# A change to a kernel

A Trainium2 kernel in raw Bass. Each change is traced through the code before it is run; then its result is given, and at the end why.

## The inputs

From the reference program:

~~~python
D_MODEL = 1024
BATCH = 1
SEQ = 1024
DEPTH = 1
HEAD_DIM = 64
A_HEADS = 8
B_HEADS = 8
IDX_HEADS = 8
IDX_DIM = 64
DILATED_PATTERNS = ((128, 1), (512, 4), (2048, 16))
TOPK_MAX = 256
D_A = A_HEADS * HEAD_DIM
D_B = B_HEADS * HEAD_DIM
D_FF = ((8 * D_MODEL + 767) // 768) * 256
ROPE_THETA = 10000.0
RMS_EPS = 1e-6
BLOCK = 128
ATTN_SCALE = HEAD_DIM ** -0.5
IDX_SCALE = (IDX_DIM ** -0.5) * (IDX_HEADS ** -0.5)
IN_SPLITS = (D_A, D_A, D_A, D_B, HEAD_DIM, HEAD_DIM, IDX_HEADS * IDX_DIM, IDX_DIM, IDX_HEADS, D_MODEL, D_MODEL)
IN_OFFSETS = tuple(int(o) for o in np.cumsum(IN_SPLITS)[:-1])
D_IN = int(sum(IN_SPLITS))
MLA_HEADS = 4
MLA_NOPE = 128
MLA_ROPE = 64
MLA_V = 128
Q_LORA = D_MODEL // 4
KV_LORA = D_MODEL // 8
MLA_QK = MLA_NOPE + MLA_ROPE
MLA_WIDTH = MLA_HEADS * MLA_V
DIFF_HEADS = 4
DIFF_D = 64
DIFF_V = 2 * DIFF_D
DIFF_QK_WIDTH = DIFF_HEADS * 2 * DIFF_D
DIFF_WIDTH = DIFF_HEADS * DIFF_V
MIX_WIDTH = MLA_WIDTH + DIFF_WIDTH
D_FF_2 = 4 * D_MODEL
def setup_inputs(seed=0):
    out = dict(first_inputs(seed))
    for name, value in second_inputs(seed + 1).items():
        if name != "x":
            out[name + "_2"] = value
    return out
def setup_inputs(seed=0):
    import zlib
    import numpy as np
    out = dict(_drawn_inputs(seed))
    spreads = {}
    factors = {'norm_mix': 4.861,
     'norm_ffn': 2.951,
     'attn_norm_w_2': 2.816,
     'q_a_norm_w_2': 8.0,
     'kv_a_norm_w_2': 8.0,
     'mla_q_norm_w_2': 8.0,
     'mla_k_norm_w_2': 8.0,
     'diff_q_norm_w_2': 5.674,
     'diff_k_norm_w_2': 6.226,
     'diff_out_norm_w_2': 41.178,
     'mlp_norm_w_2': 9.195}
    for name, (base, spread) in spreads.items():
        noise = np.random.default_rng([zlib.crc32(name.encode()), seed]).standard_normal(out[name].shape)
        drawn = base * np.exp(spread * noise) if base else spread * noise
        out[name] = __import__('jax').numpy.asarray(drawn.astype(out[name].dtype))
    for name, factor in factors.items():
        out[name] = (out[name] * factor).astype(out[name].dtype)
    return out
~~~

## The kernel

This version passes the check below. Parts that the changes do not touch are left out, as marked.

~~~python
from contextlib import ExitStack
import math
import numpy as np
import concourse.bass as bass
from concourse import mybir
F32 = mybir.dt.float32
F32R = mybir.dt.float32r
I32 = mybir.dt.int32
ACT = mybir.ActivationFunctionType
ALU = mybir.AluOpType
AX = mybir.AxisListType
P = 128
T = 1024
D = 1024
QT = T // P
DC = D // P
HALF = 512
CH = P * DC
HD = 64
# ... lines 20 to 23 left out
ATTN_SCALE = HD ** -0.5
# ... lines 25 to 59 left out
    def mark(self, *key, by=1):
        self.count += by
        self.known[key] = self.count
        return self.sem, by
    def at(self, *key):
        return self.sem, self.known.get(key, 1) if self.known is not None else 1
# ... lines 66 to 75 left out
def _emit(nc, ctx, known, a):
    base0 = (nc.sbuf_base + 63) // 64 * 64
    def at(name, offset, shape, dt=F32):
        return nc.alloc_sbuf_tensor_at(name, shape, dt, offset=base0 + offset)
    K = 1024
    G1, G2, WB, M0, X0, R0 = 0, 64 * K, 128 * K, 152 * K, 152 * K + 7424, 184 * K + 7424
    g1h, g1l = at("g1_hi", G1, [P, DC, T], F32R), at("g1_lo", G1 + 32 * K, [P, DC, T], F32R)
    g2h, g2l = at("g2_hi", G2, [P, DC, T], F32R), at("g2_lo", G2 + 32 * K, [P, DC, T], F32R)
    w_raw = [at(f"w_raw{s}", WB + 4 * K * s, [P, CH]) for s in range(2)]
    w_hi = [at(f"w_hi{s}", WB + 8 * K + 4 * K * s, [P, CH], F32R) for s in range(2)]
# ... lines 86 to 92 stand in the diff
    eps_c = at("eps_c", M0 + 6400, [P, 1])
    lam_v = at("lam_v", M0 + 6464, [HD, 8])
    lam_e = at("lam_e", M0 + 6528, [P, 4])
    mn, mnp = at("mn", M0 + 6592, [P, 8]), at("mn_part", M0 + 6624, [P, 8])
    sm = at("sm", M0 + 6656, [P, 8])
    rc = at("rc", M0 + 6720, [P, 8])
    wiT = at("wiT", M0 + 6848, [P, QT, 8])
    tab = at("tab", M0 + 7104, [HD, 4])
    edge, above = at("edge", M0 + 7168, [P, QT]), at("above", M0 + 7200, [P, QT])
    flip, spare = at("flip", M0 + 7232, [P, QT], I32), at("spare", M0 + 7264, [P, QT])
    xres = at("x_res", X0, [P, DC, T])
    ya = at("y_a", X0, [P, 4, T])
    yb = at("y_b", X0 + 16 * K, [P, 4, T])
# ... lines 106 to 132 left out
    tabf, tabh = at("tab_full", M0 + 7296, [HD, 8]), at("tab_hi", M0 + 7328, [HD, 8], F32R)
# ... lines 134 to 155 left out
    cqf = [at(f"cqf{s}", X0 + o * K, [P, T]) for s, o in enumerate((12, 20, 24))]
    sqc = [at(f"sq_c{s}", o, [P, T]) for s, o in enumerate((X0 + 16 * K, R0, G2))]
    clh = [at(f"cl_hi{s}", o * K, [P, T], F32R) for s, o in enumerate((32, 92, 100))]
    cll = [at(f"cl_lo{s}", o * K, [P, T], F32R) for s, o in enumerate((40, 96, 104))]
    rkv = at("r_kv", G1 + 48 * K, [P, T])
    cos2, sin2, turned = at("cos_2", G2 + 44 * K, [P, T]), at("sin_2", G2 + 48 * K, [P, T]), at("cos_part", G2 + 60 * K, [P, T])
    swapped = [at(f"sin_part{s}", G2 + o * K, [P, T]) for s, o in enumerate((24, 8))]
    krz, uqz = at("kr_z", G2 + 52 * K, [P, T]), [at(f"uq_z{p}", G2 + (16 + 4 * p) * K, [P, T]) for p in range(2)]
    krb = at("kr_b", X0 + 28 * K, [P, T])
    mqr = [at(f"mqr{p}", X0 + o * K, [P, T]) for p, o in enumerate((20, 24))]
    def by_head(name, first, later, dt=F32):
        bufs = [at(f"{name}_{n}", o, [P, T], dt) for n, o in enumerate((first, later))]
        return [bufs[h > 0] for h in range(4)]
    sqn, mrt = by_head("sqn", G2 + 44 * K, G1 + 52 * K), by_head("mrt", G2 + 48 * K, G1 + 8 * K)
# ... lines 170 to 175 stand in the diff
        return [bufs[n] for n in (0, 1, 0, 2)]
    HI_Q, LO_Q, HI_K, LO_K = (64, 16, 100), (68, 20, 92), (72, 24, 104), (76, 28, 96)
# ... lines 178 to 180 left out
    rq, rk, rkl, rkz = ([at(f"{name}{s}", G2 + (28 * s + o) * K, [P, T], dt) for s in range(2)] for name, o, dt in (
        ("q_rope_hl", 16, F32R), ("k_rope_hh", 20, F32R), ("k_rope_lo", 24, F32R), ("k_rope", 24, F32)))
    mvb = [at(f"mv{s}", G2 + 56 * K + 4 * K * s, [P, QT, P]) for s in range(2)]
# ... lines 184 to 186 left out
    B_AT = {B11: G2, T1: G2 + 8 * K, B21: G2 + 16 * K, T2: G2 + 24 * K, B22: G1, T4: G1 + 8 * K, T3: G1 + 16 * K}
# ... lines 188 to 210 left out
    def sig(name):
        return Signal(ctx.enter_context(nc.semaphore(name)), known.setdefault(name, {}))
    w_in_dma = [sig(f"w_loaded{s}") for s in range(2)]
    s_whi, s_wlo = sig("w_hi_done"), sig("w_lo_done")
    s_big = sig("big_done")
    s_rel = sig("big_released")
    s_arel = sig("big_read_act")
# ... lines 218 to 246 left out
    s_gt, s_sg = sig("gate_scaled"), sig("gate_done")
    s_mg, s_mgh, s_mgl = sig("merged"), sig("merged_hi"), sig("merged_lo")
# ... lines 249 to 254 stand in the diff
    s_ur = [[sig(f"up_weights_loaded{s}{t}") for t in range(2)] for s in range(2)]
    s_as, s_ah, s_al = sig("weight_sum"), sig("weight_block_hi"), sig("weight_block_lo")
# ... lines 257 to 343 left out
        stage = "lin" if name == "va0" else "rope"
# ... lines 345 to 405 left out
    def attend(units, filler, late, before=None):
# ... lines 407 to 468 left out
    filler, late = {}, {}
# ... lines 470 to 475 left out
    late[3], late[5] = [("lamp",)], [("lam",)]
# ... lines 477 to 485 left out
    for tiles, after in zip(batches[1:], ranks[1:]):
# ... lines 487 to 526 left out
    add("dv0")
    add("dnorm", "dk", 0)
    add("v_t", "dv0")
# ... lines 530 to 535 stand in the diff
            27: [("uqr",)],
            28: [("mh", 0), ("mn0", "k", 0)],
            29: [("ksum", 0), ("v_t", "mv0"), ("mn0", "q", 0)],
# ... lines 539 to 542 left out
    carry = attend_pairs([(s, ti) for h in range(4) for s in d_steps[h] for ti in range(2)], filler, early, late)
# ... lines 544 to 549 left out
    early, late = {}, {}
    late[2] = [("dsq", "do", 2)]
    early[4] = [("donorm", 2)]
    late[4] = [("dsq", "do", 3)]
    early[6] = [("donorm", 3)]
    for h in range(3):
        u = 8 * h
        late[u] = [("mh", h + 1)]
        late[u + 1] = [("v_t", f"mv{h + 1}"), ("mn0", "q", h + 1)]
        early[u + 3] = [("mn1", "q", h + 1), ("mn2", "q", h + 1)]
# ... lines 560 to 565 stand in the diff
    carry = attend_pairs([(s, ti) for h in range(4) for s in m_steps[h] for ti in range(2)], {}, early, late)
    last_product(carry)
    add("y2split", 3)
    for j in range(DC):
        add("out2", j)
    add("ss", "mlp2")
# ... lines 572 to 577 left out
    for n in reversed([n for n, x in enumerate(S) if x[0] == "donorm" or (x[0] == "dnorm" and x[2])]):
        S.insert(apply_at(n, *S[n]), ("apply", *S[n]))
    def chunk_of(stage, x):
        if stage in ("rope", "lin"):
            return x[0]
        if stage in ("kiwi", "kbvb", "uqr"):
# ... lines 584 to 588 left out
        if stage in ("up", "mh", "out"):
# ... lines 590 to 595 left out
        elif stage in ("mlp1", "mlp2"):
# ... lines 597 to 688 left out
    def nb_of(key):
        return nb["f"] if key == "attn2" else nb["x" if key == "mix" else "r"]
# ... lines 691 to 697 left out
    def out_norm(h):
        return (sqy, rty) if h < 2 else (sqo, rto)
    def ss_of(key):
        return nb_of(key)["ss"]
# ... lines 702 to 728 left out
    def _(pe):
# ... lines 730 to 760 left out
        def passes(out, m, slot, terms, first=0, last=None):
            total = 3 * len(terms)
            for p in range(first, total if last is None else last):
                col, hi, lo, ready = terms[p // 3]
                if ready is not None and p % 3 == 0:
                    pe.wait_ge(*ready)
# ... lines 767 to 771 left out
        def weight_job(name, key, m, terms, by=s_rel, end=True):
# ... lines 773 to 783 left out
        def chunk_terms(xh, xl, n=DC, k0=0, ready=None, col=0):
            return [(col + P * k, xh[:, k0 + k, :], xl[:, k0 + k, :], ready(k) if ready else None) for k in range(n)]
        def full_product(key, by, terms, ready=None):
            out = take(key, by)
            for n, (w, x) in enumerate(terms):
                if ready is not None and n == len(terms) - 1:
                    pe.wait_ge(*ready)
                for h in range(2):
                    ins = pe.matmul(out[:, HALF * h:HALF * h + HALF], w, x[:, HALF * h:HALF * h + HALF],
                                    start=n == 0, stop=n == len(terms) - 1)
            ins.then_inc(*s_big.mark(*key))
        def sum_of_squares(key):
            pe.wait_ge(*s_ss.at(key, DC - 2))
            full_product(("ss", key), s_arel, [(ones[:, :], ss_of(key)[:, :]), (ones[:, :], nb_of(key)["sq"][(DC - 1) % 2][:, :])],
                         ready=s_sq.at(key, DC - 1))
        def to_tokens(name, src, r0, m, ready, per_bank):
            pe.wait_ge(*ready)
            for b in range(QT // per_bank):
                if tn[0] >= 2:
                    pe.wait_ge(s_te.sem, tn[0] - 1)
# ... lines 804 to 810 left out
        pe.wait_ge(*s_mm.at("ones"))
# ... lines 812 to 817 left out
        for stage, *x in S:
            if stage == "biasrow":
                pe.wait_ge(*s_dv.at("onehot"))
                pe.wait_ge(*s_mm.at("tabr"))
                for q in range(2):
                    out = take(("br", q), s_arel)
                    for b in range(2):
                        ins = pe.matmul(out[0:8, HALF * b:HALF * b + HALF], tabr[:, :],
                                        ohr[:, T * q + HALF * b:T * q + HALF * b + HALF], start=True, stop=True)
                    ins.then_inc(*s_big.mark("br", q))
            elif stage == "lam":
                pe.wait_ge(*s_mm.at("lamp"))
                out = take(("lam",), s_arel)
                pe.matmul(out[:, 0:2], ones[0:HD, :], lam_v[:, 4:6], start=True, stop=True).then_inc(*s_big.mark("lam"))
            elif stage == "xin":
                j, = x
                pe.wait_ge(*s_xl[j].at("xin", j))
                if j >= 3:
                    pe.wait_ge(*s_nl.at("mix", j - 3))
                if j % 3 == 2:
# ... lines 838 to 841 left out
            elif stage == "ss":
# ... lines 843 to 845 left out
                        sum_of_squares(key)
                    continue
                if key in ("q_a", "kv_a"):
                    parts = (0, 1) if key == "q_a" else (2,)
                    for n in parts:
                        pe.wait_ge(*s_sq.at("c", n))
                    full_product(("ss", key), s_arel, [(ones[:, :], sqc[n][:, :]) for n in parts])
                    continue
                pe.wait_ge(*(s_ssd if key == "attn2" else s_ss).at(key, DC - 1))
                full_product(("ss", key), s_rel if key == "attn2" else s_arel, [(ones[:, :], ss_of(key)[:, :])])
            elif stage in ("rope", "lin"):
                name, = x
                norm = "mix" if name[:2] in ("qi", "va", "qa", "ka", "qb") else "attn2"
                gh, gl = (g1h, g1l) if norm == "mix" else (g2h, g2l)
                first = name in ("qi0", "dv0")
                weight_job(name, (name,), P, chunk_terms(gh, gl, ready=(lambda k: s_nl.at(norm, k)) if first else None),
                           by=s_arel if stage == "rope" else s_rel)
            elif stage == "ahead":
                weave(x[0])
            elif stage == "begin":
                name = weights_at(stage, x)
                gh, gl = (g2h, g2l) if x[0] == "krope" or (x[0] == "lin" and name[0] in "dc") else (g1h, g1l)
                job.update(name=name, key=(name,), m=P, terms=chunk_terms(gh, gl), done=0, bank=None,
                           by=s_rel if gh is g2h or name[:2] == "va" else s_arel)
            elif stage in ("kiwi", "kbvb"):
                weight_job(stage, (stage,), HD + 8 if stage == "kiwi" else P, chunk_terms(g1h, g1l), by=s_arel)
# ... lines 872 to 877 left out
            elif stage == "v_t":
                name, = x
                src = vf if name[0] == "v" else (dvf if name[0] == "d" else mvf[int(name[2])])
                ready = s_rel.at("mh", int(name[2]), "v") if name[0] == "m" else s_rel.at(name)
                if name == "dv0":
                    ready = s_hn.at("dv0")
# ... lines 884 to 1008 left out
            elif stage in BLOCKED:
# ... lines 1010 to 1032 left out
                for q in range(7):
                    pe.wait_ge(*s_blo.at(out_stage, q))
                    if q == 4:
                        pe.wait_ge(*s_arel.at("ss", key))
# ... lines 1037 to 1051 left out
                for gi, (f0, fn) in enumerate(groups1 if one else groups2):
# ... lines 1053 to 1056 left out
                    if gi == 3 and not one:
                        s_big.count = b1
                        for j in range(DC):
                            pe.wait_ge(s_wlo.sem, w1 + j + 1)
                            pe.wait_ge(*(s_rel.at(stage, j - 2) if j >= 2 else s_rel.at(stage, "part", gi - 1, DC - 2 + j)))
                            ready = (lambda k: s_xlo.at(stage, f0 + k)) if j == 0 else None
                            passes(big[(p0 + j) % 2], P, (w1 + j) % 2, chunk_terms(gh, gl, fn, ready=ready)).then_inc(*s_big.mark(stage, j))
# ... lines 1064 to 1068 left out
                    with pe.Fori(0, DC // 2, 1) as i:
                        for u in range(2):
# ... lines 1071 to 1074 left out
                            ready = (lambda k: s_xlo.at(stage, f0 + k)) if u == 0 else (lambda k: None)
                            passes(big[(p0 + u) % 2], P, (w1 + u) % 2, chunk_terms(gh, gl, fn, ready=ready)).then_inc(s_big.sem, 1)
# ... lines 1077 to 1087 left out
            elif stage in ("mlp1", "mlp2"):
# ... lines 1089 to 1094 left out
                for gi, (f0, fn) in enumerate(groups):
# ... lines 1096 to 1112 left out
                    with pe.Fori(0, n_down // 2, 1) as i:
                        for u in range(2):
                            pe.wait_ge(s_wlo.sem, i * 2 + (w1 + u + 1))
                            pe.wait_ge(s_rel.sem, i * 2 + (r1 + u - 1))
                            ready = (lambda k: (s_mgl.sem, a1 + k + 1) if k >= fn - 2 else None) if u == 0 else (lambda k: None)
                            passes(big[(p0 + u) % 2], P, (w1 + u) % 2, chunk_terms(g1h, g1l, fn, ready=ready)).then_inc(s_big.sem, 1)
# ... lines 1119 to 1128 left out
            elif stage == "dnorm":
                which, h = x
                pe.wait_ge(*s_msq.at(which, h))
                sq, _ = head_norm(which, h)
                full_product(("dnorm", which, h), s_arel, [(blocks[:, :], sq[:, :])])
            elif stage == "donorm":
                h, = x
                pe.wait_ge(*s_msq.at("do", h))
                full_product(("donorm", h), s_arel, [(ones[:, :], out_norm(h)[0][:, :])])
            elif stage == "uqr":
                terms = lambda pr: [(2 * P * k + P * pr, clh[k][:, :], cll[k][:, :], s_nl.at("c", k)) for k in range(2)]
                for pr in range(2):
                    weight_job("uqr", ("uqr", pr), P, terms(pr), end=pr == 1)
            elif stage == "mh":
# ... lines 1143 to 1145 left out
                weight_job(f"mh{h}", ("mh", h, "q"), P, q, end=False)
                weight_job(f"mh{h}", ("mh", h, "k"), P, kv(0), end=False)
# ... lines 1148 to 1155 stand in the diff
        pt_log = []
        def split(w):
# ... lines 1158 to 1163 left out
            act.activation(w_hi[w % 2][:, 0:n], w_raw[w % 2][:, 0:n], ACT.Copy).then_inc(*s_whi.mark(w))
        def norm(key, j, xj, ready, gain, dest, free=(), scale=1.0):
            act.wait_ge(*ready)
# ... lines 1167 to 1171 left out
            for part in ("square", "hi") if last else ("hi", "square"):
                if part == "hi" and dest is not None:
                    act.activation(dest, xj, ACT.Copy, scale=gains[:, g:g + 1]).then_inc(*s_nh.mark(key, j))
                if part == "square":
                    if j >= 2:
                        act.wait_ge(*(s_ssd if key == "attn2" else s_ss).at(key, j - 2))
                    act.activation(n["sq"][j % 2][:, :], xj, ACT.Square, scale=scale).then_inc(*s_sq.mark(key, j))
        def weight_hi(stage, q, n):
# ... lines 1180 to 1187 left out
            act.activation(ah[q][:, :], az[q][:, :] if src is None else src, ACT.Copy).then_inc(*s_ah.mark(stage, q, n))
        def read_bank(key, dest, width, free=()):
# ... lines 1190 to 1195 left out
            act.activation(dest, src, ACT.Copy).then_inc(*s_te.mark(*key))
            tn[0] += 1
        def root(key, mean, dest, free=(), final=None):
# ... lines 1199 to 1205 left out
            act.activation(dest, big[pair[key]][:, :], ACT.Ln, scale=mean, bias=eps_c[:, :]).then_inc(*s_arel.mark(*key))
            act.wait_ge(*s_arel.at(*key))
# ... lines 1208 to 1211 left out
        def take_out(key, rows):
# ... lines 1213 to 1218 left out
            act.activation(zb[0:rows, :], big[pair[key]][0:rows, :], ACT.Copy).then_inc(*s_arel.mark(*key))
            swap_log.append(key)
        exps, scales = [], []
        def scale_next():
# ... lines 1223 to 1225 left out
            for lane, i, m in lanes(st, 0):
                p, c = st["prob"][0][n % 2][:, lane, 0:keys(st, i)], 4 * (n % 2) + 2 * lane
                act.activation(p, p, ACT.Copy, scale=rc[:, c:c + 1]).then_inc(*s_nrm.mark(s, lane))
        def exp_next():
            if exps:
                key, ready, p, c = exps.pop(0)
                act.wait_ge(*s_rel.at(*ready))
                act.activation(p, p, ACT.Exp, scale=-1.0, bias=mn[:, c:c + 1], accum_out=sm[:, c:c + 1]).then_inc(*s_ex.mark(*key))
        act.wait_ge(*s_mm.at("ones"))
        for stage, *x in S:
# ... lines 1236 to 1247 left out
            if stage == "gate":
# ... lines 1249 to 1255 left out
                act.activation(gst(j)[:, :], big[pair[(name,)]][:, :], ACT.Copy).then_inc(*s_arel.mark(name))
            if stage == "iparts":
# ... lines 1258 to 1261 left out
                for m in range(2):
                    r = slice(HD * m, HD * m + HD)
                    act.activation(qst[c % 2][m][r, :], qab[c % 2][r, :], ACT.Copy).then_inc(*s_ih.mark(c, m))
            elif stage == "kparts":
                act.wait_ge(*s_dup.at("kiwi"))
                act.activation(kih[:, :], kib[:, :], ACT.Copy).then_inc(*s_ih.mark("k"))
            elif stage == "biasrow":
                for q in range(2):
                    act.wait_ge(*s_big.at("br", q))
                    act.activation(brow[:, T * q:T * q + T], big[pair[("br", q)]][0:8, :], ACT.Copy).then_inc(*s_arel.mark("br", q))
            elif stage == "lam":
                act.wait_ge(*s_big.at("lam"))
                act.activation(lam_e[:, 0:2], big[pair[("lam",)]][:, 0:2], ACT.Exp).then_inc(*s_arel.mark("lam"))
# ... lines 1275 to 1281 left out
            elif stage == "ss" and x[0] == "attn2":
                t, u = nb["r"]["sq"]
                act.wait_ge(*s_rel.at("ss", "attn2"))
                act.activation(u[:, :], t[:, :], ACT.Ln, scale=1 / D, bias=eps_c[:, :]).then_inc(*s_arel.mark("ln", "attn2"))
                act.wait_ge(*s_arel.at("ln", "attn2"))
                act.activation(u[:, :], u[:, :], ACT.Exp, scale=-0.5).then_inc(*s_r.mark("ss", "attn2"))
# ... lines 1288 to 1303 left out
            elif stage == "idx":
                c, = x
                for hh in range(2):
                    for i in range(2, QT):
# ... lines 1308 to 1312 left out
                        act.activation(rel[rn[0] % 2][:, 0:n], big[pair[key]][:, 0:n], ACT.Relu).then_inc(*s_arel.mark(*key))
# ... lines 1314 to 1398 left out
            elif stage in BLOCKED:
# ... lines 1400 to 1407 left out
                def read(m, q, dest, scale=1.0):
                    act.wait_ge(s_st.sem, st0 + 7 * m + q + 1)
                    act.activation(dest, tbank[q][:, :], ACT.Copy, scale=scale).then_inc(*s_ar.mark(stage, m, q))
                def act_hi(gi, k):
# ... lines 1412 to 1414 left out
                    act.activation(gh[:, k, :], gl[:, k, :].bitcast(F32), ACT.Copy).then_inc(*s_mgh.mark(stage, f))
                for m in range(NJ):
# ... lines 1417 to 1422 left out
                    else:
                        act.wait_ge(*s_r.at("ss", "ffn" if one else "mlp2"))
                    read(m, 0, crow[1][:, 0:HALF])
                    read(m, 1, crow[1][:, HALF:T], -1.0)
                    if m == 0:
                        act.wait_ge(*s_bf.at(out_stage, T4))
                        act.activation(bh[T4][:, :, :], bz[T4][:, :, :], ACT.Copy).then_inc(*s_bh.mark(out_stage, T4))
# ... lines 1430 to 1432 left out
                        act.activation(bh[T3][:, :, :], bz[T3][:, :, :], ACT.Copy).then_inc(*s_bh.mark(out_stage, T3))
# ... lines 1434 to 1478 left out
            elif stage in ("mlp1", "mlp2"):
# ... lines 1480 to 1482 left out
                for gi, (f0, fn) in enumerate(groups1 if one else groups2):
# ... lines 1484 to 1492 left out
                    with act.Fori(0, n_up // 2, 1) as i:
                        for u in range(2):
# ... lines 1495 to 1497 left out
                            act.activation(w_hi[sl][:, :], w_raw[sl][:, :], ACT.Copy).then_inc(s_whi.sem, 1)
# ... lines 1499 to 1501 left out
                            elif one:
                                act.wait_ge(s_rel.sem, i * 2 + (r0 + 2))
                                act.activation(g1h[:, i, :], tact[:, :], ACT.Copy).then_inc(s_mgh.sem, 1)
                            else:
                                act.wait_ge(s_dv.sem, i * 2 + (v0 + u + 1))
                                act.activation(g1h[:, i * 2 + u, :], tact[:, :], ACT.Copy).then_inc(s_mgh.sem, 1)
# ... lines 1508 to 1517 left out
                    else:
                        l1 = [w_in_dma[s].base("before", w1) for s in range(2)]
                        s_whi.count += DC
                        with act.Fori(0, DC // 2, 1) as i:
                            for u in range(2):
# ... lines 1523 to 1525 left out
                                act.activation(w_hi[sl][:, :], w_raw[sl][:, :], ACT.Copy).then_inc(s_whi.sem, 1)
            elif stage == "dsq" and x[0] != "do":
                which, h = x
                z = (dqb if which == "dq" else dkb)[h % 2]
                sq, _ = head_norm(which, h)
# ... lines 1531 to 1533 left out
                elif h >= 2:
                    act.wait_ge(*s_big.at("donorm", h - 2))
                act.activation(sq[:, :], z[:, :], ACT.Square).then_inc(*s_msq.mark(which, h))
            elif stage == "dsq":
                _, h = x
                act.wait_ge(*s_oe.at(d_steps[h][-1]))
                if h == 3:
                    act.wait_ge(*s_big.at("donorm", 2))
                elif h < 2:
                    act.wait_ge(*s_big.at("dnorm", "dk", h + 1))
                act.activation(out_norm(h)[0][:, :], yd[:, h, :], ACT.Square).then_inc(*s_msq.mark("do", h))
# ... lines 1545 to 1554 left out
            elif stage == "mn0":
# ... lines 1556 to 1558 left out
                sqz, mrz = norm_bufs(which, h)
                if n == 1:
                    act.wait_ge(*s_big.at("ss", "q_a"))
                elif n:
                    act.wait_ge(*s_big.at("mn", *mnorms[n - 1]))
# ... lines 1564 to 1567 left out
                        act.wait_ge(*s_hn.at("mk", h - 1))
                    act.activation(mrt[h][r, :], mqr[h // 2][r, :], ACT.Square)
                else:
# ... lines 1571 to 1576 stand in the diff
                if which == "q":
                    r = slice(HD * (h % 2), HD * (h % 2) + HD)
                    ins = act.activation(rq[h % 2][r, :], qrt[h][r, :], ACT.Copy)
                else:
                    ins = act.activation(rk[h % 2][:, :], rkz[h % 2][:, :], ACT.Copy)
                ins.then_inc(*s_mhi.mark(which, "rope", h))
                act.wait_ge(*s_hn.at(f"m{which}", h))
                hi, z = (qnh, qz) if which == "q" else (knh, kz)
                act.activation(hi[h][:, :], z[h][:, :], ACT.Copy).then_inc(*s_mhi.mark(which, h))
            elif stage == "mn2":
                which, h = x
                n = mnorms.index((which, h))
                root(("mn", which, h), 1 / MLA_QK, norm_bufs(which, h)[1][:, :],
                     [s_hn.at(*(("m" + mnorms[n - 1][0], mnorms[n - 1][1])))] if n > 1 else [])
            if stage == "cnorm":
# ... lines 1592 to 1595 left out
                act.activation(clh[n][:, :], cqf[n][:, :], ACT.Copy, scale=gains[:, g:g + 1]).then_inc(*s_nh.mark("c", n))
                if n == 1:
                    act.wait_ge(*s_rel.at(*final_score(d_steps[2][-1])))
                act.activation(sqc[n][:, :], cqf[n][:, :], ACT.Square).then_inc(*s_sq.mark("c", n))
    @block.vector
    def _(dve):
# ... lines 1602 to 1606 left out
        def rope(key, z, rows, ready):
# ... lines 1608 to 1615 left out
            dve.wait_ge(*ready)
            dve.tensor_tensor(rot1[0:rows, :], z[0:rows, :], cosr[0:rows, :], ALU.mult).then_inc(*s_cos.mark(*key))
        def norm_lo(key, j, xj, gain, hi, lo):
            g = GAINS[gain][0] + j
            dve.wait_ge(*s_nh.at(key, j))
            dve.scalar_tensor_tensor(out=lo, in0=xj, scalar=gains[:, g:g + 1], in1=hi.bitcast(F32), op0=ALU.mult,
                                     op1=ALU.subtract).then_inc(*s_nl.mark(key, j))
        def block_operands(stage, key, j):
            jj = j % 4
            gain = lambda at_j: gains[:, GAINS[key][0] + at_j:GAINS[key][0] + at_j + 1]
            def half_lo(q, at_j, part):
                dve.wait_ge(*s_bh.at(stage, q, at_j % 4))
                dve.scalar_tensor_tensor(out=bl[q][:, at_j % 4, :], in0=xres[:, at_j, part], scalar=gain(at_j),
                                         in1=bh[q][:, at_j % 4, :].bitcast(F32), op0=ALU.mult,
                                         op1=ALU.subtract).then_inc(*s_blo.mark(stage, q))
            if j < 4:
                dve.tensor_tensor(bz[T1][:, jj, :], xres[:, j, 0:HALF], xres[:, j, HALF:T],
                                  ALU.subtract).then_inc(*s_bf.mark(stage, T1, jj))
                half_lo(B11, j, slice(0, HALF))
            else:
# ... lines 1636 to 1640 left out
                dve.tensor_tensor(bl[T1][:, jj, :], bz[T1][:, jj, :], bh[T1][:, jj, :].bitcast(F32),
                                  ALU.subtract).then_inc(*s_blo.mark(stage, T1))
                half_lo(B21, j, slice(0, HALF))
            if j == DC - 1:
                for n in range(4):
                    half_lo(B22, 4 + n, slice(HALF, T))
                for q, at_j in ((T4, 4), (T3, 0)):
                    for n in range(4):
                        dve.scalar_tensor_tensor(out=bz[q][:, n, :], in0=xres[:, at_j + n, 0:HALF], scalar=gain(at_j + n),
                                                 in1=bz[T2][:, n, :], op0=ALU.mult,
                                                 op1=ALU.subtract).then_inc(*s_bf.mark(stage, q))
        def sum_squares_2(j):
            sq, total = nb_of("attn2")["sq"][j % 2][:, :], ss_of("attn2")[:, :]
            dve.wait_ge(*s_sq.at("attn2", j))
            if j == 0:
                dve.tensor_copy(total, sq).then_inc(*s_ssd.mark("attn2", j))
            else:
                dve.wait_ge(*s_ssd.at("attn2", j - 1))
                dve.tensor_tensor(total, total, sq, ALU.add).then_inc(*s_ssd.mark("attn2", j))
# ... lines 1660 to 1664 left out
        def out_copied(j):
            dve.wait_ge(*s_big.at("yout", j))
            if j >= 2:
                dve.wait_ge(*s_out[j % 2].at(j - 2))
# ... lines 1669 to 1675 stand in the diff
                dve.wait_ge(*s_cst[3].at())
                g = GAINS["dout"][0]
                step(dve.tensor_scalar(gains[:, g:g + 1], gains[:, g:g + 1], 1.0 - LAM_INIT, None, ALU.mult), "gain")
                g, ga, gb = (GAINS[n][0] for n in ("both", "final", "attn2"))
                step(dve.tensor_tensor(gains[:, g:g + DC], gains[:, ga:ga + DC], gains[:, gb:gb + DC], ALU.mult), "gains")
                dve.tensor_tensor(lam_v[:, 4:6], lam_v[:, 0:4:2], lam_v[:, 1:4:2], ALU.mult).then_inc(*s_mm.mark("lamp"))
            elif stage == "biasrow":
                dve.wait_ge(*s_cst[0].at())
                dve.wait_ge(*s_mm.at("ones"))
                step(dve.tensor_copy(ohr[:, :], oh[:, :]), "onehot")
                for n in range(4):
                    ins = dve.tensor_scalar(tabf[:, 2 * n:2 * n + 2], ones[0:HD, 0:2], tab[:, n:n + 1], 1.0 / ATTN_SCALE, ALU.mult, ALU.mult)
                step(ins, "tf")
                step(dve.tensor_copy(tabh[:, :], tabf[:, :]), "th")
                dve.tensor_copy(tabr[0:32, :], tabf[0:32, :])
                dve.tensor_tensor(tabr[32:HD, :], tabf[32:HD, :], tabh[32:HD, :].bitcast(F32),
                                  ALU.subtract).then_inc(*s_mm.mark("tabr"))
            elif stage == "lam":
                dve.wait_ge(*s_arel.at("lam"))
                dve.scalar_tensor_tensor(out=lam_e[:, 2:3], in0=lam_e[:, 1:2], scalar=LAM_INIT, in1=lam_e[:, 0:1],
                                         op0=ALU.subtract, op1=ALU.subtract).then_inc(*s_fin.mark("lam"))
# ... lines 1697 to 1713 left out
            elif stage == "ss":
                key, = x
                t, u = nb["r"]["sq"]
                if key == "final":
                    dve.wait_ge(*s_r.at("ss", key))
                    step(dve.tensor_tensor(t[:, :], r_fin[:, :], r_fin[:, :], ALU.mult), "r_fin squared")
                elif key == "attn2":
                    dve.wait_ge(*s_big.at("ss", key))
                    dve.tensor_tensor(t[:, :], big[pair[("ss", key)]][:, :], t[:, :], ALU.mult).then_inc(*s_rel.mark("ss", key))
                    dve.wait_ge(*s_r.at("ss", key))
                    step(dve.tensor_tensor(r_rep[:, :], r_fin[:, :], u[:, :], ALU.mult), "r of both")
                else:
                    dve.wait_ge(*s_r.at("ss", key))
# ... lines 1727 to 1760 left out
            elif stage == "cnorm":
# ... lines 1762 to 1764 left out
                dve.scalar_tensor_tensor(out=cll[n][:, :], in0=cqf[n][:, :], scalar=gains[:, g:g + 1], in1=clh[n][:, :].bitcast(F32),
                                         op0=ALU.mult, op1=ALU.subtract).then_inc(*s_nl.mark("c", n))
# ... lines 1767 to 1786 left out
            elif stage == "idx":
                c, = x
                dve.wait_ge(*s_te.at("t", "wi", 0))
                for hh in range(2):
                    for i in range(2, QT):
# ... lines 1792 to 1796 left out
                        dve.wait_ge(*s_arel.at(*key))
# ... lines 1798 to 1803 left out
            elif stage == "iparts":
                c, = x
                for m in range(2):
                    r = slice(HD * m, HD * m + HD)
                    dve.wait_ge(*s_ih.at(c, m))
                    dve.tensor_tensor(qil[c % 2][r, :], qab[c % 2][r, :], qst[c % 2][m][r, :].bitcast(F32),
                                      ALU.subtract).then_inc(*s_il.mark(c, m))
            elif stage == "kparts":
                dve.wait_ge(*s_ih.at("k"))
                dve.tensor_tensor(kil[:, :], kib[:, :], kih[:, :].bitcast(F32), ALU.subtract).then_inc(*s_il.mark("k"))
# ... lines 1814 to 1948 left out
            elif stage in ("ysplit", "y2split"):
                for j in x or range(DC):
                    if stage == "y2split":
                        src, hi, lo, key = (ym[:, j, :] if j < 4 else yd[:, j - 4, :]), g1h[:, j, :], g1l[:, j, :], ("y2", j)
                    else:
                        src, hi, lo, key = (ya[:, j, :] if j < 4 else yb[:, j - 4, :]), g2h[:, j, :], g2l[:, j, :], (j,)
# ... lines 1955 to 1976 left out
            elif stage in BLOCKED:
# ... lines 1978 to 1983 left out
                def block_lo(q):
                    dve.wait_ge(*(s_bh.at(out_stage, q, 3) if q == T2 else s_bh.at(out_stage, q)))
                    dve.wait_ge(*s_bf.at(out_stage, T3))
                    dve.tensor_tensor(bl[q][:, :, :], bz[q][:, :, :], bh[q][:, :, :].bitcast(F32),
                                      ALU.subtract).then_inc(*s_blo.mark(out_stage, q))
# ... lines 1989 to 1996 left out
                def act_lo(gi, k):
# ... lines 1998 to 2000 left out
                    dve.tensor_tensor(gl[:, k, :], gl[:, k, :].bitcast(F32), gh[:, k, :].bitcast(F32),
                                      ALU.subtract).then_inc(*s_xlo.mark(stage, f))
# ... lines 2003 to 2117 left out
            elif stage == "x1":
# ... lines 2119 to 2121 left out
                dve.wait_ge(*s_sq.at("attn2", j))
                dve.scalar_tensor_tensor(out=xj, in0=xj, scalar=gains[:, gcol:gcol + 1], in1=r_fin[:, :], op0=ALU.mult,
                                         op1=ALU.mult).then_inc(*s_hn.mark("x1", j))
            elif stage == "apply" or (stage == "dnorm" and not x[1]):
# ... lines 2126 to 2131 left out
                else:
                    h, = x
                    key, gain, z, out = ("donorm", h), "dout", yd[:, h, :], ("do", h)
                rt = head_norm(which, h)[1] if stage == "dnorm" else out_norm(h)[1]
# ... lines 2136 to 2139 left out
            elif stage == "ksum" or (stage == "mn0" and x != ["k", 0]):
                which, h = x if stage == "mn0" else ("k", 0)
                r = slice(HD * (h % 2), HD * (h % 2) + HD)
                rows = r if which == "q" else slice(0, HD)
# ... lines 2144 to 2149 stand in the diff
                g = GAINS[f"m{which}_r"][0]
                mrz = norm_bufs(which, h)[1]
# ... lines 2152 to 2164 left out
            elif stage == "mn3" and x[0] == "k":
                h = x[1]
                dve.wait_ge(*s_mhi.at("k", "rope", h))
                dve.tensor_tensor(rkl[h % 2][:, :], rkz[h % 2][:, :], rk[h % 2][:, :].bitcast(F32), ALU.subtract).then_inc(*s_mlk.mark("k", h))
                dve.wait_ge(*s_mhi.at("k", h))
                dve.tensor_tensor(knl[h][:, :], kz[h][:, :], knh[h][:, :].bitcast(F32), ALU.subtract).then_inc(*s_mlk.mark("kr", h))
    @block.gpsimd
    def _(pool):
        def split(w):
# ... lines 2174 to 2177 left out
            pool.tensor_tensor(w_lo[s][:, 0:n], w_raw[s][:, 0:n], w_hi[s][:, 0:n].bitcast(F32), ALU.subtract).then_inc(*s_wlo.mark(w))
# ... lines 2179 to 2183 left out
        def weight_lo(stage, n, q):
# ... lines 2185 to 2189 left out
            pool.tensor_tensor(al[q][:, :], az[q][:, :] if src is None else src, ah[q][:, :].bitcast(F32),
                               ALU.subtract).then_inc(*s_al.mark(stage, n, q))
# ... lines 2192 to 2209 left out
        def add_squares(key, j):
# ... lines 2211 to 2214 left out
            sq = n["sq"][j % 2][:, :]
# ... lines 2216 to 2244 left out
        for stage, *x in S:
# ... lines 2246 to 2251 left out
            elif stage == "gate":
                z, name = gst(x[0]), chunk_of(stage, x)
                pool.wait_ge(*s_arel.at(name))
# ... lines 2255 to 2268 left out
            elif stage == "mn3" and x[0] == "q":
# ... lines 2270 to 2273 left out
                pool.tensor_tensor(qrl[h][r, :], qrt[h][r, :], rq[h % 2][r, :].bitcast(F32), ALU.subtract).then_inc(*s_mlq.mark("rope", h))
                pool.wait_ge(*s_mhi.at("q", h))
                pool.wait_ge(*s_mlq.at("rope", h))
                pool.tensor_tensor(qnl[h][:, :], qz[h][:, :], qnh[h][:, :].bitcast(F32), ALU.subtract).then_inc(*s_mlq.mark("q", h))
            elif stage == "up":
                j, = x
                pool.wait_ge(*s_mgh.at("m", j))
                pool.tensor_tensor(g1l[:, j, :], ta[:, :], g1h[:, j, :].bitcast(F32), ALU.subtract).then_inc(*s_mgl.mark("m", j))
# ... lines 2282 to 2305 left out
            elif stage in ("mlp1", "mlp2"):
                one = stage == "mlp1"
                for gi, (f0, fn) in enumerate(groups1 if one else groups2):
# ... lines 2309 to 2316 left out
                    with pool.Fori(0, n_up // 2, 1) as i:
                        for u in range(2):
                            sl = (w0 + u + 1) % 2
                            pool.wait_ge(s_whi.sem, i * 2 + (w0 + u + 2))
                            pool.tensor_tensor(w_lo[sl][:, :], w_raw[sl][:, :], w_hi[sl][:, :].bitcast(F32),
                                               ALU.subtract).then_inc(s_wlo.sem, 1)
# ... lines 2323 to 2610 left out
~~~

## The check

Each version is built for the chip and then run in the instruction-level simulator with its race detector on. The run must end, and the outputs must be finite and agree with the reference within bounds. A version can fail by a data race, a semaphore race, a deadlock, NaN or inf, wrong values, a read of memory that it has not written, or a refusal by the build. The simulator fills memory that was never written with NaN and refuses most reads of bytes that still belong to an earlier tile.

## Change 1, to the kernel above

~~~diff
--- before.py
+++ after.py
@@ -86,7 +86,7 @@
     w_lo = [at(f"w_lo{s}", WB + 16 * K + 4 * K * s, [P, CH], F32R) for s in range(2)]
     r_rep = at("r_rep", M0, [P, T])
     ident = at("ident_sb", M0 + 4096, [P, P])
-    ones = at("ones_sb", M0 + 4608, [P, P])
+    ones, ones_r = (at(n, M0 + 4608, [P, P], dt) for n, dt in (("ones_sb", F32), ("ones_r", F32R)))
     blocks = at("blocks_sb", M0 + 5120, [P, P])
     causal = at("causal_sb", M0 + 5632, [P, P])
     gains = at("gains", M0 + 6144, [P, 58])
@@ -170,6 +170,9 @@
     qrt, qrl = (by_head(n, G2 + 52 * K, G1 + 56 * K, dt) for n, dt in (("q_rope", F32), ("q_rope_lo", F32R)))
     sqk, mrk = at("sqn_k", X0 + 16 * K, [P, T]), at("mrt_k", G2 + 8 * K, [P, T])
     norm_bufs = lambda which, h: (sqk, mrk) if (which, h) == ("k", 0) else (sqn[h], mrt[h])
+    sqn_lo, mrt_hi = by_head("sqn_lo", G2 + 44 * K, G1 + 52 * K, F32R), by_head("mrt_hi", G2 + 48 * K, G1 + 8 * K, F32R)
+    sqk_lo, mrk_hi = at("sqn_k_lo", X0 + 16 * K, [P, T], F32R), at("mrt_k_hi", G2 + 8 * K, [P, T], F32R)
+    norm_parts = lambda which, h: (sqk_lo, mrk_hi) if (which, h) == ("k", 0) else (sqn_lo[h], mrt_hi[h])
     mvf = by_head("mv_f", R0, G1 + 36 * K)
     def per_head(name, offsets, dt=F32R):
         bufs = [at(f"{name}{n}", o * K, [P, T], dt) for n, o in enumerate(offsets)]
@@ -249,6 +252,7 @@
     s_yh, s_yl = sig("y_hi"), sig("y_lo")
     s_mm, s_msq = sig("max_prepared"), sig("head_squares")
     s_hn = sig("head_normed")
+    s_sqh, s_sql = sig("head_squares_hi"), sig("head_squares_lo")
     s_mhi, s_mlq, s_mlk, s_mlo = sig("head_hi"), sig("query_lo"), sig("key_lo"), sig("query_rope_lo_placed")
     s_ptu = sig("pt_used")
     s_bf, s_bh, s_blo = sig("block_formed"), sig("block_hi"), sig("block_lo")
@@ -530,6 +534,7 @@
     early = {8 * h + 6: [("dnorm", "dk", h + 1)] for h in range(3)}
     filler[24] = [("krope", "kr", ("tables", "b2"))]
     early[24] = [("cnorm", "cq0")]
+    early[30] = [("mnh", "k", 0), ("mnh", "q", 0)]
     mnorms = [(q, h) for h in range(4) for q in "qk"]
     late = {25: [("cnorm", "cq1"), ("cnorm", "ckv")],
             26: [("ss", "q_a"), ("ss", "kv_a")],
@@ -560,6 +565,9 @@
         early.setdefault(u + 4, []).extend([("mn0", "k", h + 1), ("mn3", "q", h + 1)])
         early[u + 5] = [("mn1", "k", h + 1), ("mn2", "k", h + 1)]
         late[u + 5] = [("mn3", "k", h + 1)]
+    for h in range(3):
+        late.setdefault(8 * h + 2, []).append(("mnh", "q", h + 1))
+        late.setdefault(8 * h + 4, []).append(("mnh", "k", h + 1))
     late[25] = [("y2split", 4), ("y2split", 5)]
     late[27] = [("y2split", 6), ("y2split", 7)]
     late[29] = [("y2split", 0), ("y2split", 1), ("y2split", 2)]
@@ -1148,8 +1156,10 @@
                 weight_job(f"mh{h}", ("mh", h, "v"), P, kv(1))
             elif stage == "mn1":
                 which, h = x
-                pe.wait_ge(*s_mm.at("mn", which, h))
-                full_product(("mn", which, h), s_arel, [(ones[:, :], norm_bufs(which, h)[0][:, :])])
+                lo, hi = norm_parts(which, h)
+                pe.wait_ge(*s_sqh.at("mn", which, h))
+                full_product(("mn", which, h), s_arel, [(ones_r[:, :], hi[:, :]), (ones_r[:, :], lo[:, :])],
+                             ready=s_sql.at("mn", which, h))
     @block.scalar
     def _(act):
         tn, pn, rn = [0], [0], [0]
@@ -1571,6 +1581,10 @@
                     act.wait_ge(*(s_hn.at("mq", h) if h else s_rot.at("uqr", 0)))
                     act.activation(mrz[0:HD, :], krb[0:HD, :], ACT.Square)
                 act.activation(sqz[:, :], (qz if which == "q" else kz)[h][:, :], ACT.Square).then_inc(*s_msq.mark(which, h))
+            elif stage == "mnh":
+                which, h = x
+                act.wait_ge(*s_mm.at("mn", which, h))
+                act.activation(norm_parts(which, h)[1][:, :], norm_bufs(which, h)[0][:, :], ACT.Copy).then_inc(*s_sqh.mark("mn", which, h))
             elif stage == "mn3":
                 which, h = x
                 act.wait_ge(*s_hn.at(f"m{which}r", h))
@@ -1669,7 +1683,9 @@
             for h in range(2):
                 ins = dve.tensor_copy(yst[j % 2][:, 4 * h:4 * h + 4, :].rearrange("p i m -> p (i m)"), (tbank, obank)[j % 2][h][:, :])
             ins.then_inc(*s_rel.mark("yout", j))
-        dve.memset(ones[:, :], 1.0)
+        dve.memset(ones[:, :], 1.0).then_inc(*s_mm.mark("ones_set"))
+        dve.wait_ge(*s_mm.at("ones_set"))
+        dve.tensor_copy(ones_r[:, :], ones[:, :])
         dve.memset(eps_c[:, :], EPS).then_inc(*s_mm.mark("ones"))
         for stage, *x in S:
             if stage == "lamp":
@@ -2144,6 +2160,11 @@
                 dve.wait_ge(*s_msq.at(which, h))
                 sqz, mrz = norm_bufs(which, h)
                 dve.tensor_tensor(sqz[rows, :], sqz[rows, :], mrz[rows, :], ALU.add).then_inc(*s_mm.mark("mn", which, h))
+            elif stage == "mnh":
+                which, h = x
+                lo, hi = norm_parts(which, h)
+                dve.wait_ge(*s_sqh.at("mn", which, h))
+                dve.tensor_tensor(lo[:, :], norm_bufs(which, h)[0][:, :], hi[:, :].bitcast(F32), ALU.subtract).then_inc(*s_sql.mark("mn", which, h))
             elif stage == "mn2":
                 which, h = x
                 dve.wait_ge(*s_r.at("mn", which, h))
~~~

### Trace

1. The hunks in order.
 - `ones_r` is an F32R name on the bytes of `ones` (M0+4608).
 - `sqn_lo`, `mrt_hi`, `sqk_lo` and `mrk_hi` are F32R names on the bytes of `sqn`, `mrt`, `sqk` and `mrk`; `norm_parts` picks them.
 - Semaphores `s_sqh` and `s_sql` are new.
 - `early[30]` gets `mnh` for k0 and q0.
 - `late[8h+2]` and `late[8h+4]` get `mnh` q and k for h+1.
 - PE `mn1` becomes two F32R products.
 - ACT `mnh` writes hi, and DVE `mnh` writes lo.
 - DVE start-up gains a signal, a wait and a `tensor_copy` into `ones_r`.

2. Addresses. `sqn` is built with offsets G2+44K and G1+52K, and `sqn_lo` with the same pair. `mrt` and `mrt_hi` both use G2+48K and G1+8K. `sqk_lo` is at X0+16K and `mrk_hi` at G2+8K, as their F32 twins. No bytes are added. The names `sqn_lo_0`, `mrt_hi_1`, `sqn_k_lo` and `ones_r` clash with none printed.

3. Start-up. `memset(ones)` marks `ones_set`, count 1; DVE waits for 1, then copies `ones` into `ones_r` over identical bytes, then `memset(eps_c)` marks `ones`, count 2. Can a PE reader of `ones_r` pass before the copy ends? The copy has no increment, but the Trainium skill's PSUM page calls the VectorE queue strict FIFO, and the following signalled instruction is on that queue. The read-after-write between memset and copy, which the skill's VectorE page says DRAIN does not cover, is closed by the new wait. All other users of `s_mm` go by key, and the marks printed for it are all on DVE, so the shift by one is carried through. The copy's output matches its input element for element, so the split-halves order of a 2-port mode changes nothing.

4. Who writes hi before it is read? ACT: `wait_ge(*s_mm.at("mn", which, h))`, then a Copy of `norm_bufs[0]` into `norm_parts[1]`, marking `s_sqh`. The whole of `sqz` was written by the ACT Square (`s_msq`), DVE waited on that and added the rope rows, marking `s_mm`. Both parts of the source are therefore ordered. The destination is `mrz`: ACT squared the rope rows there and DVE read them in the same add. That read ends before `s_mm`, so overwriting `mrz` is safe.

5. Does hi write more rows than `mn0` did? Yes: `mn0` writes `mrt[h][r, :]` or `mrz[0:HD, :]`, while hi takes all 128. First trip: `mrt[0]` sits on `sin_2` and `mrk` on `sin_part1`. `mn0` k0 waits `s_rot.at("uqr", 0)` before touching `mrk`. Could another operand live in rows 64 to 127 longer? `sin_2`, `sin_part1` and `cos_2` are [P, T] tables, and the uqr products are `weight_job(..., P, ...)`, so their readers span both row halves. `mn0` q0 already puts a full 128-row Square on `cos_2`. The exact wait in front of the q0 rope square is left out. The half-row write over `sin_2` needs the same readers gone as the full one does.

6. Middle trip, head 1. `mrt[1]` is G1+8K. In `mn0` q1, ACT waits `s_hn.at("mk", 0)`; in k1 it waits `s_hn.at("mq", 1)`, which follows the reading of q1's root. The root later writes all rows of the same buffer under a free list naming the preceding `s_hn`. The hi write comes after the `mn0` of its own head and so inherits these waits. Last trip, head 3: q3 waits on mk2, k3 on mq3, with the same pair of buffers.

7. DVE lo: waits `s_sqh`, then computes `sqz - hi` into the bytes of `sqz`. ACT's read of `sqz` ended before `s_sqh`. PE's first term reads only hi, its second reads lo behind `ready=s_sql`. In `full_product`, `ready` applies at `n == len(terms) - 1`, which is n=1, before both halves. `start` is true at n=0 for each 512-column half and false at n=1, so each bank gets hi then adds lo.

8. Reuse after the product. `mn2`'s root writes `mrt` after reading the bank that `s_big` marks. That mark is on the last matmul, and the skill's TensorE page gives matmuls program-order completion, so both terms have been read. DVE's read of hi precedes `s_sql`, which PE awaited before that matmul. The next Square on `sqn` waits `s_big.at("mn", *mnorms[n - 1])`, covering the DVE lo write as well.

9. Positions. For h=0: `mn0` q1 in late 1, `mnh` in late 2, `mn1` in early 3; `mn0` k1 in early 4, `mnh` in late 4, `mn1` in early 5. For h=2 the trips fall at 17, 18, 19, 20, 20, 21. `late[2]` and `late[4]` already hold `dsq`, and `setdefault(...).append` keeps those; the later assignments printed are to 25, 27 and 29. Head 0: `mn0` k0 in late 28, `ksum` and `mn0` q0 in 29, `mnh` in early 30. The line placing `mn1` of head 0 is left out.

10. Could the new waits form a cycle? Each engine walks one list S. ACT `mnh` waits on a DVE mark from an earlier entry; DVE `mnh` waits on ACT in the same entry; PE `mn1` waits on both, from an earlier entry. Neither `mnh` branch waits on `mn1`. PE and Pool need nothing for `mnh`, and it does not match the printed stage tests such as `stage == "mn0"`. The tails of `chunk_of` and `weights_at` are left out.

11. Operand legality. Weight and moving operand are both F32R, each written through an F32R name: `ones_r` by DVE, hi by ACT, lo by DVE. Bitcast to F32 for the subtraction keeps both inputs 4-byte. All start at partition 0, so no quadrant mismatch arises. Copy sits in every activation set according to the skill's ScalarE page.

12. Values. The value 1.0 survives rounding; hi+lo restores the squares to far better than one rounding, and the sum feeds a mean and root. Nothing is dropped: rope rows are inside `sqz` before hi is taken.

13. The riskiest access is hi over the live `mrt` bytes; `s_mm` closes it in front and `s_big` behind. Two semaphores are added and the total is not printed. No printed line leads to a failure, so the forecast is a pass, with the unseen placement of head 0's `mn1` as the main remainder.

Verdict before the run: it passes the check (chance of passing: 84 in 100).

### Result

The version read memory that it had not written, or went out of bounds.

~~~text
RuntimeError: Attempt to read data for sbuf tensor ones_sb_61 (id: 18) accessed memory that's potentially conflicting with
  - ones_r_62 (line 79, 
~~~

## Trying a fix

The message refuses a read of `ones_sb`, because `ones_r` was written later on the same bytes. Change 1 puts both names at `M0 + 4608`. `memset` fills `ones`, then the added `tensor_copy` writes all 128 columns through `ones_r`. Nothing rewrites `ones` afterwards, yet `biasrow`, `lam`, `sum_of_squares` and `donorm` still read it. Equal values do not help, as the bytes now belong to the other tensor. This repair keeps both uses of 1.0 under one tensor. Separate bytes would need 512 per partition, and the span from `tab_hi`'s end at `M0 + 7360` to `X0` is only 64. An F32 view of `ones_r` serves every reader by its old name. `sqn`/`sqn_lo` and `mrt`/`mrt_hi` need no such cure: each F32 name is rewritten before it is read again.

~~~diff
--- before.py
+++ after.py
@@ -87,5 +87,6 @@
     r_rep = at("r_rep", M0, [P, T])
     ident = at("ident_sb", M0 + 4096, [P, P])
-    ones, ones_r = (at(n, M0 + 4608, [P, P], dt) for n, dt in (("ones_sb", F32), ("ones_r", F32R)))
+    ones_r = at("ones_r", M0 + 4608, [P, P], F32R)
+    ones = ones_r[:, :].bitcast(F32)
     blocks = at("blocks_sb", M0 + 5120, [P, P])
     causal = at("causal_sb", M0 + 5632, [P, P])
~~~

With one tensor on these bytes, no later owner can displace `ones`. Slicing an access pattern again has a printed precedent in `full_product`, and F32 views of F32R tensors are common here. The last write is still the F32R copy, so the products keep a rounded weight. The risks are a left-out use that needs a tensor handle, an objection to the F32 `memset` on an F32R tensor, and a hidden fault in the new `mnh` steps. No bytes or semaphores are added. Chance of passing: 80 in 100.

The patched version passed the check.

The pass confirms that one owner for the bytes at `M0 + 4608` is enough, with the F32 `memset` through the view accepted. It does not say which read was refused. The patch only quiets the check: the program keeps the same addresses, values and waits, and it was not run on a chip. No part of the change or overlap is given up. The start-up copy still has no increment of its own.

## Why change 1 failed

The deciding rule is the check's: most reads of bytes that still belong to another tensor are refused, whatever values they hold. Before the change these bytes had one shown name, so F32 readers met no other owner.

A chip has no tensor names. The copy stores the value 1.0 over 1.0, and readers wait behind the same marks in both versions, so only the checker objects to these reads.

The trace in hindsight. Step 3 went wrong. It asked whether "a PE reader of `ones_r`" could pass too early, and noted "identical bytes", but never asked who still reads `ones` after the copy. Equal values were assumed to make the aliasing harmless. The unchanged line `full_product(("donorm", h), s_arel, [(ones[:, :], out_norm(h)[0][:, :])])` and the `tabf` line in `biasrow` showed reads under the displaced name. Step 2 listed shared addresses and checked only name clashes and size. Step 13 then called hi over `mrt` the riskiest access and said that no printed line leads to a failure; those reads do.

The other new pairs differ: steps 4 to 8 give the order in which each head's Square and root refill those bytes, and the patched version keeps these pairs.

Step 3 also closed the unsignalled copy with strict FIFO. That is queue order, and it serves here: the signalled `memset(eps_c)` follows the copy on the same queue. The patched version has the same unsignalled copy, so this did not cause the result. The `memset` is waited for, so even a reader that came before the copy ended would find 1.0 in those bytes.

To carry over. When a change adds a second tensor name over live bytes and writes through it, list every unchanged later read under the old name. The simulator refuses most such reads even when the values are identical, unless the bytes are first written again under the old name.
